# A change to a kernel

A Trainium2 kernel in Tile. Each change is traced through the code before it is run; then its result is given, and at the end why.

## The inputs

From the reference program:

~~~python
D_MODEL = 1024
BATCH = 1
SEQ = 256
DEPTH = 2
GRID_W = 64
CTX_LEN = 256
HEAD_DIM = 64
BLK = 128
WINDOW = 128
ROPE_THETA = 10000.0
EPS = 1e-6
NEG = -1e30
N_HEADS_A = 8
N_KV_A = 2
GROUP_A = N_HEADS_A // N_KV_A
N_HEADS_B = 8
N_KV_B = 2
GROUP_B = N_HEADS_B // N_KV_B
QA_W = N_HEADS_A * HEAD_DIM
KVA_W = N_KV_A * HEAD_DIM
QB_W = N_HEADS_B * HEAD_DIM
KVB_W = N_KV_B * HEAD_DIM
IN_AB = QA_W + 2 * KVA_W + QB_W + 2 * KVB_W
AB_SPLITS = (QA_W, QA_W + KVA_W, QA_W + 2 * KVA_W, QA_W + 2 * KVA_W + QB_W, QA_W + 2 * KVA_W + QB_W + KVB_W)
MIX_AB = QA_W + QB_W
N_HEADS_C = 8
DV_C = 2 * HEAD_DIM
IN_C = 3 * N_HEADS_C * DV_C
MIX_C = N_HEADS_C * DV_C
N_GROUPS = 4
EXPERTS_PER_GROUP = 8
N_EXPERTS = N_GROUPS * EXPERTS_PER_GROUP
TOP_K = 2
D_EXPERT = 512
N_EVEN = (DEPTH + 1) // 2
N_ODD = DEPTH // 2
DEPTH_2 = 1
CHUNK = 64
Q_BLOCK = 128
MIX_WIDTH = D_MODEL
CONV_CH = MIX_WIDTH // 2
CONV_K = 31
N_HEADS = 8
V_HEAD_DIM = (MIX_WIDTH - CONV_CH) // N_HEADS
def setup_inputs(seed=0):
    out = dict(first_inputs(seed))
    for name, value in second_inputs(seed + 1).items():
        if name != "x":
            out[name + "_2"] = value
    return out
def setup_inputs(seed=0):
    import zlib
    import numpy as np
    out = dict(_drawn_inputs(seed))
    spreads = {}
    factors = {'b_mod': 2.765,
     'norm_mix': 4.337,
     'qn_a': 8.0,
     'kn_a': 8.0,
     'sink_a': 8.0,
     'qn_b': 8.0,
     'kn_b': 8.0,
     'qn_c': 7.095,
     'kn_c': 8.0,
     'lam_c': 3.909,
     'subln_c': 4.886,
     'b_group': 5.686,
     'b_expert': 8.0,
     'b_ada_2': 4.264,
     'norm_mix_2': 8.0,
     'conv_b_2': 8.0,
     'conv_ln_g_2': 50.429,
     'conv_ln_b_2': 64.0,
     'q_a_norm_2': 8.0,
     'kv_a_norm_2': 8.0,
     'q_norm_2': 8.0,
     'k_norm_2': 8.0,
     'norm_ffn_2': 6.728,
     'b_group_2': 8.0,
     'b_expert_2': 32.544}
    for name, (base, spread) in spreads.items():
        noise = np.random.default_rng([zlib.crc32(name.encode()), seed]).standard_normal(out[name].shape)
        drawn = base * np.exp(spread * noise) if base else spread * noise
        out[name] = __import__('jax').numpy.asarray(drawn.astype(out[name].dtype))
    for name, factor in factors.items():
        out[name] = (out[name] * factor).astype(out[name].dtype)
    return out
~~~

## The kernel

This version passes the check below. Parts that the changes do not touch are left out, as marked.

~~~python
import itertools
import math
from contextlib import ExitStack, nullcontext
import numpy as np
import concourse.bass as bass
import concourse.tile as tile
from concourse import mybir
F32 = mybir.dt.float32
F32R = mybir.dt.float32r
I32 = mybir.dt.int32
AF = mybir.ActivationFunctionType
OP = mybir.AluOpType
AX = mybir.AxisListType
PSUM = bass.MemoryType.PSUM
D = 1024
NE = 32
# ... lines 17 to 21 left out
def _constants():
    p = np.arange(128)
    blocks, off = [], 0
    def add(name, a):
        nonlocal off
        a = np.asarray(a, np.float32)
        _CST[name] = (off, a.shape[1])
        blocks.append(a)
        off += a.shape[1]
    add("ident", np.eye(128))
    add("before", (p[:, None] < p[None, :]))
    add("ones", np.ones((128, 128)))
# ... lines 34 to 38 left out
    ang = np.concatenate([(pos // 64).astype(np.float32)[:, None] * inv,
                          (pos % 64).astype(np.float32)[:, None] * inv], axis=-1)
    for n, f in (("cos", np.cos), ("sin", np.sin)):
        t = f(ang.astype(np.float32)).reshape(2, 128, 32)
        add(n, np.concatenate([t[0], t[1]], axis=1))
# ... lines 44 to 49 left out
    return np.concatenate(blocks, axis=1)
_CONST = _constants()
_PACK = {}
def _pack(inputs):
    blocks, off = [], 0
    def add(name, a):
        nonlocal off
        _PACK[name] = (off, a.shape[1])
        blocks.append(a)
        off += a.shape[1]
    get = lambda name: np.asarray(inputs[name])
    same = lambda name: np.broadcast_to(get(name).reshape(1, -1), (128, get(name).size))
# ... lines 62 to 70 left out
    for m, (g, e) in enumerate(((get("b_group")[i], get("b_expert")[i]) for i in range(2))):
        add(f"br{m}", np.broadcast_to(np.concatenate([g, e])[None], (128, 36)))
    add("br2", np.concatenate([same("b_group_2"), same("b_expert_2")], axis=1))
    add("subln", get("subln_c").reshape(128, 1))
    taps = np.concatenate([get("conv_w_2")[0], get("conv_b_2"), get("conv_ln_g_2"), get("conv_ln_b_2")], axis=0)
    add("conv", taps.reshape(34, 4, 128).transpose(2, 1, 0).reshape(128, 136))
    add("ga", np.concatenate([get("q_a_norm_2")[0].reshape(2, 128), get("kv_a_norm_2")], axis=0).T)
    add("gn", np.concatenate([same("q_norm_2"), same("k_norm_2")], axis=1))
    return np.ascontiguousarray(np.concatenate(blocks, axis=1))
def _router(inputs):
    get = lambda name: np.asarray(inputs[name])
    cat = lambda n: np.concatenate([get("w_group" + n), get("w_expert" + n)], axis=2)
    w = np.concatenate([cat(""), cat("_2")], axis=0).reshape(3, 128, 8, 36)
    return np.concatenate([w, np.zeros((3, 128, 8, 28), np.float32)], axis=3).reshape(3, 128, 512)
TAGS = {"w": (2048, 7), "r": (2048, 1), "x": (2048, 8), "a4": (1024, 3), "a2": (512, 5), "j": (640, 5), "m2": (512, 2), "bc": (1024, 2)}
SMALL = {"sm": (32, 16), "sj": (32, 8), "sa": (4, 40), "sg": (1, 4)}
BANKS = {"S": 2, "PT": 2, "O": 1, "pj": 2, "acc": 1}
# ... lines 88 to 100 left out
class Experts:
    def __init__(self, net, mats, p, tag):
# ... lines 103 to 105 left out
        for i, w in enumerate(mats):
            n = w.shape[2]
            ev = w.rearrange("(q e) (p k) n -> q e p k n", e=2, p=128)
            per = min(2048 // n, ev.shape[3])
            for e in range(2):
                v = ev[p, e] if isinstance(p, int) else ev[bass.ds(p, 1), e].rearrange("o p k n -> p (o k) n")
                for k in range(0, v.shape[1], per):
                    todo[i, k // per, e] = v[:, k:k + per, :]
            self.W.append(lambda e, k, i=i, per=per: self.tile_((i, k // per, e))[:, k % per, :])
        self.todo = {at: todo[at] for at in sorted(todo)}
    def tile_(self, at):
        if at in self.todo:
            self.got[at] = self.net.load(self.todo.pop(at), self.tag())
        return self.got[at]
    def start(self, n=None):
        for at in list(self.todo)[:n]:
            self.tile_(at)
        return self.W
class Net:
    def __init__(self, tc, I, out, taps=None):
        self.tc, self.nc, self.I, self.out, self.taps = tc, tc.nc, I, out, taps or {}
# ... lines 127 to 129 left out
        self.cp = e(tc.tile_pool(name="const", bufs=1))
        self.tp = e(tc.tile_pool(name="tiles", bufs=1))
        self.pp = e(tc.tile_pool(name="ps", bufs=1, space=PSUM))
        self.dp = e(tc.tile_pool(name="dram", bufs=1, space=bass.MemoryType.DRAM))
# ... lines 134 to 141 left out
    def t(self, tag, cols=None):
        n, bufs = TAGS[tag]
        return self.tp.tile([128, n], F32, name=self.n(tag), tag=tag, bufs=bufs)[:, :cols or n]
    def sm(self, n, tag="sm", dt=F32):
        size, bufs = SMALL[tag]
        assert n <= size
        return self.tp.tile([128, size], dt, name=self.n(tag), tag=tag, bufs=bufs)[:, :n]
    def p(self, tag, cols=512):
        return self.pp.tile([128, 512], F32, name=self.n(tag), tag=tag, bufs=BANKS[tag])[:, :cols]
    def keep(self, n, name, dt=F32):
        return self.cp.tile([128, n], dt, name=name, tag=name)
    def load(self, src, tag="w"):
        r, c = src.shape[1], src.shape[2]
# ... lines 155 to 157 left out
    def c(self, name):
        o, n = _CST[name]
        return self.cst[:, o:o + n]
# ... lines 161 to 163 left out
    def copy(self, out, in_, eng=None):
        if eng is None:
            self.alt ^= 1
            eng = "va"[self.alt]
        if eng == "v":
            self.nc.vector.tensor_copy(out, in_)
        else:
            self.nc.scalar.activation(out, in_, AF.Copy)
    def affine(self, out, in_, scale, bias):
        self.alt ^= 1
        if self.alt:
            self.nc.vector.tensor_scalar(out, in_, scale, bias, op0=OP.mult, op1=OP.add)
        else:
            self.last_affine = self.nc.scalar.activation(out, in_, AF.Identity, bias=bias, scale=scale)
    def split(self, w, hi, lo):
        half = w.shape[1] * 5 // 8
        for a, eng in ((slice(0, half), self.nc.vector), (slice(half, w.shape[1]), self.nc.gpsimd)):
            self.copy(hi[:, a], w[:, a], "a")
            eng.tensor_tensor(lo[:, a], w[:, a], hi[:, a], op=OP.subtract)
        return hi, lo
    def split_weights(self, tiles, tags):
        part = lambda w, tag: self.t(tag).bitcast(F32R)[:, :w.shape[1] * w.shape[2]].rearrange(
            "p (r c) -> p r c", r=w.shape[1])
        return [self.split(w, part(w, "w"), part(w, tag)) for w, tag in zip(tiles, tags)]
    def product(self, out, a, b, first, last):
        terms = ((0, 0), (0, 1), (1, 0))[:2 * len(a) - 1]
        for i, (x, y) in enumerate(terms):
            self.nc.tensor.matmul(out, a[x], b[y], start=first and i == 0, stop=last and i == len(terms) - 1)
    def warm(self, n):
        if n:
            ps = self.p("acc")
            for _ in range(n):
                self.tc.keep_in_program_order(self.nc.tensor.matmul(ps, self.c("ident"), self.cst[:, 0:512], start=True, stop=True))
    def last_pe(self):
        return next(i for i in reversed(self.nc.cur_bb.bb.instructions) if i.engine == mybir.EngineType.PE)
    def rsqrt(self, out, ss, n, cols, tag="sm"):
        ms = self.sm(cols, tag)
        self.nc.vector.tensor_scalar(ms, ss, 1.0 / n, EPS, op0=OP.mult, op1=OP.add)
        self.nc.gpsimd.tensor_tensor(out, ms, self.neghalf[:, :cols], op=OP.pow)
    def setup(self):
        nc, I = self.nc, self.I
        self.cst = self.keep(_CONST.shape[1], "cst")
        self.xs = self.cp.tile([128, 4, D], F32, name="xs", tag="xs")
        self.pack = self.keep(I["pack"].shape[1], "pack")
# ... lines 208 to 213 left out
        self.cstat = self.cp.tile([128, 2, 8, 32], F32, name="cstat", tag="cstat")
        nc.vector.memset(self.cstat, 0.0)
        for name, m, col in (("c", 0, 0), ("c_ctx", 0, 1), ("c_2", 1, 0)):
            nc.scalar.activation(self.cstat[:, m, :, col], self.small(name), AF.Silu)
        self.modv = [self.dp.tile([2, 6 * D], F32, name=f"modv{m}", tag=f"modv{m}") for m in range(3)]
    def mods(self, m, wm, bm, which, groups, hooks=None):
        nc = self.nc
        v = wm.rearrange("(p k) n -> p k n", k=8)
        rows = 2 if which == 0 else 1
        for g in groups:
            cols = slice(g * 2048, (g + 1) * 2048)
            bias = self.t("m2")
            nc.gpsimd.memset(bias, 0.0)
            for r in range(rows):
                nc.gpsimd.dma_start(bias[r:r + 97:32], bm[cols].rearrange("(j n) -> j n", j=4))
            acc = self.p("acc")
            for k in range(8):
# ... lines 231 to 235 left out
                if k == 7:
                    row = self.t("m2")
                    nc.vector.tensor_tensor(row, acc, bias, op=OP.add)
                    if hooks is not None and g in hooks:
                        hooks[g](row)
                    for r in range(rows):
                        nc.gpsimd.dma_start(self.modv[m][r, cols].rearrange("(j n) -> j n", j=4), row[r:r + 97:32, :])
                yield
    def columns(self, t, row, rows):
        nc = self.nc
        ps = self.p("PT", 16 * rows).rearrange("p (k n) -> p k n", k=8)
        one = self.c("ident").rearrange("p (v h r) -> p h v r", v=2, h=2)
        for k, h in itertools.product(range(8), range(2)):
            nc.tensor.matmul(ps[64 * h:64 * h + 64, k, :], row[:, k:512:8], one[:, h, :, 0:rows],
                             start=(k == 0), stop=(k == 7), tile_position=(0, 64 * h))
        nc.vector.tensor_copy(t, ps.rearrange("p k (v r) -> p r v k", v=2))
    def mod_tile(self, name, rows):
        return self.cp.tile([128, rows, 2, 8], F32, name=name, tag=name)
    def gain(self, t, norm, rows):
        nc = self.nc
        g = self.small(norm).rearrange("p (o k) -> p o k", o=1).to_broadcast([128, rows, 8])
        nc.vector.scalar_tensor_tensor(t[:, :, 1], t[:, :, 1], 1.0, g, op0=OP.add, op1=OP.mult)
    def from_dram(self, t, m, v0, rows):
        for r in range(rows):
            self.nc.gpsimd.dma_start(t[:, r], self.modv[m][r, v0 * D:(v0 + 2) * D].rearrange("(v p k) -> p v k", v=2, k=8))
    def spread(self, t, row):
        self.nc.gpsimd.dma_start(t, row.rearrange("(o n) -> o n", o=1).to_broadcast([128, row.shape[0]]))
        return t
    def bcast(self, row):
        return self.spread(self.t("bc"), row)
    def make_hT(self, tiles, cols, split=False, parts=None, warm=0):
# ... lines 267 to 273 left out
        for i0 in range(0, len(tiles), 2):
            xn = [self.t("a4"), self.t("a4")]
            for i in range(2):
                ss, r = self.sm(1, "sa"), self.sm(1, "sa")
# ... lines 278 to 282 left out
                if parts:
                    self.copy(parts[0][:, i], xn[i], "a")
                    nc.gpsimd.tensor_tensor(parts[1][:, i], xn[i], parts[0][:, i], op=OP.subtract)
            col = cols[i0 // 2]
            for k0 in range(0, 8, 2):
                ps = self.p("PT" if k0 % 4 else "S").rearrange("p (k t) -> p k t", k=2)
                for k in range(2):
                    for i in range(2):
                        nc.tensor.transpose(ps[:, k, i * 128:(i + 1) * 128],
                                            xn[i][:, (k0 + k) * 128:(k0 + k + 1) * 128], self.c("ident"))
                at = [b[k0 // per][:, k0 % per:k0 % per + 2, i0 * 128:(i0 + 2) * 128] for b in hT]
                h = self.t("j", 512).rearrange("p (k t) -> p k t", k=2) if split else at[0]
                for k in range(2):
                    self.affine(h[:, k], ps[:, k], col[:, 1, k0 + k:k0 + k + 1], col[:, 0, k0 + k:k0 + k + 1])
                if split:
                    self.copy(at[0], h)
                    (nc.gpsimd if k0 % 4 else nc.vector).tensor_tensor(at[1], h, at[0], op=OP.subtract)
        part = lambda b, k: b[k // per][:, k % per, :]
        return lambda k: [part(b, k) for b in hT] if split else part(hT[0], k)
    def numerators(self, S, nk, f, sink=None):
        nc = self.nc
        P = self.t("a2", nk)
        mx, nb, den = (self.sm(1, "sa") for _ in range(3))
        nc.vector.tensor_reduce(mx, S, axis=AX.X, op=OP.max, negate=True)
        if sink is None:
            nc.vector.tensor_tensor(nb, mx, f, op=OP.mult)
        else:
            nc.vector.tensor_scalar(nb, mx, f, sink[1], op0=OP.mult, op1=OP.min)
        nc.scalar.activation(P, S, AF.Exp, bias=nb, scale=f, accum_out=den)
        if sink is not None:
            es = self.sm(1, "sa")
            nc.scalar.activation(es, nb, AF.Exp, bias=sink[0])
            nc.vector.tensor_tensor(den, den, es, op=OP.add)
        return P, den
    def probs(self, *args):
# ... lines 318 to 320 left out
        if self.ring % SC == 0:
            self.nc.scalar.activation(P, P, AF.Copy, scale=r)
# ... lines 323 to 325 left out
    def transpose_probs(self, P, PT, a):
        nkc = P.shape[1] // 128
        ps = self.p("PT", nkc * 128).rearrange("p (c q) -> p c q", c=nkc)
        for c in range(nkc):
            self.nc.tensor.transpose(ps[:, c, :], P[:, c * 128:(c + 1) * 128], self.c("ident"))
        self.ring += 1
        self.copy(PT[:, 0:nkc, a * 128:(a + 1) * 128], ps, "v" if self.ring % 4 == 0 else "a")
    def mixer_ab(self, cols, mods_first, mods0, mods1):
        nc, I = self.nc, self.I
# ... lines 335 to 340 left out
        def project(half, W, fill):
# ... lines 342 to 348 left out
            def turn(qk, t):
                tq = self.p("PT").rearrange("p (g t) -> p g t", g=4)
                for g in range(4):
                    nc.tensor.transpose(tq[:, g, :], qk[:, 2 * g:2 * g + 2], self.c("ident"))
                self.copy(q[:, :, t * 128:(t + 1) * 128], tq)
                tk = self.p("PT", 128)
                nc.tensor.transpose(tk, qk[:, 8:10], self.c("ident"))
                for v in range(2):
                    self.copy(kz[64 * v:64 * v + 64, v, t * 128:(t + 1) * 128], tk[64 * v:64 * v + 64])
            for t in range(4):
                ps = [self.p("pj"), self.p("pj", 256)]
# ... lines 360 to 373 left out
                ss, r = self.sm(10, "sj"), self.sm(10, "sj")
                nc.vector.tensor_reduce(ss, sq, axis=AX.X, op=OP.add)
# ... lines 376 to 380 left out
                if late:
                    turn(*late)
                late = (self.rope(sg, 10, t - 2) if t >= 2 else sg, t)
                fill(2)
            turn(*late)
            return q, kz, V
        def attend(half, q, kz, V, fill):
            if half:
                aT = self.t("x").rearrange("p (c r t) -> r p c t", c=4, r=2)
            else:
                aT = [self.t("bc").rearrange("p (c t) -> p c t", c=4) for _ in range(2)]
            for lat in range(2):
                nk = 512 if lat else 256
                for v in range(2):
                    for g0 in (0, 2):
                        pts = []
                        for g in (g0, g0 + 1):
                            h = 4 * v + g
                            PT = self.t("a4", nk * 2).rearrange("p (c q) -> p c q", q=256)
# ... lines 400 to 417 left out
                        self.copy(aT[lat][:, 2 * v + g0 // 2, :], o)
# ... lines 419 to 425 left out
        W = []
# ... lines 427 to 436 left out
        W = [chunk(1, i) for i in range(3)]
# ... lines 438 to 463 left out
    def out_steps(self, aT, W, tiles, gt, fill=None, n_fill=0):
        nc = self.nc
        W = self.split_weights(W, "xx")
        rows = 2 * len(W)
        at = [self.t("x", 512 * rows).bitcast(F32R).rearrange("p (i c t) -> i p c t", i=2, c=rows) for _ in aT]
        aT = [self.split(a, *b) for a, b in zip(aT, at)]
        for i, t in enumerate(tiles):
            for n in range(2):
                ps = self.p("pj")
                for k in range(rows):
                    self.product(ps, [a[:, k, i % 2 * 128:i % 2 * 128 + 128] for a in aT[i // 2]],
                                 [b[:, k % 2, n * 512:(n + 1) * 512] for b in W[k // 2]], k == 0, k == rows - 1)
# ... lines 476 to 482 left out
    def moe(self, m, tiles, gate_rows, cols, experts):
        nc = self.nc
        T = len(tiles)
        wr = self.t("j", 512).rearrange("p (k n) -> p k n", k=8)
        nc.scalar.dma_start(wr.rearrange("p k n -> p (k n)"), self.I["router"][m])
        br = self.small(f"br{m}")
        self.turn = -1
        self.cycle = ["w"] * TAGS["w"][1] + ["x"] * (TAGS["x"][1] - (T if T == 2 else 1)) + ["r"] * TAGS["r"][1]
        E = [experts(p, self.slot_tag) for p in range(16)]
        loads = ((e, at) for e in E for at in list(e.todo))
        def ahead(n):
            for e, at in itertools.islice(loads, n):
                e.tile_(at)
        ahead(7 if T == 4 else NA)
        if T == 2:
            hs = [self.t("x").bitcast(F32R).rearrange("p (t d) -> p t d", t=2) for _ in range(2)]
        else:
            rows = [self.t("x").rearrange("p (t d) -> p t d", t=2) for _ in range(T // 2)]
            hd = self.dp.tile([T * 128, D], F32, name=f"hd{m}", tag=f"hd{m}")
        hT = self.make_hT(tiles, cols, parts=hs if T == 2 else None, warm=WA[m])
        h = lambda t: [a[:, t] for a in hs]
        gates = [self.bcast(self.modv[m][r, 5 * D:6 * D]) for r in gate_rows]
        with self.tc.high_priority():
            lT = self.p("O", T * 128)
            for k in range(8):
                e = k % 2
                nc.tensor.matmul(lT[64 * e:64 * e + 64], wr[:, k, :], hT(k), start=(k == e), stop=(k == 6 + e),
                                 tile_position=(0, 64 * e))
            ls = self.t("a2", T * 128)
            half = T * 64
            self.copy(ls[:, :half], lT[:, :half], "v")
            self.copy(ls[:, half:], lT[:, half:], "a")
            lg = self.p("pj", T * 36).rearrange("p (t n) -> p t n", t=T)
# ... lines 516 to 522 stand in the diff
                    for k0 in (0, 4):
                        ps = self.p("PT" if k0 else "S").rearrange("p (k q) -> p k q", k=4)
                        for k in range(4):
# ... lines 526 to 574 stand in the diff
        f = lambda a: a[:, :T * n].rearrange("p (t n) -> p t n", t=T)
        b = lambda a: a[:, :T].rearrange("p (t o) -> p t o", o=1).to_broadcast([128, T, n])
        io = self.c("iota")[:, :n].rearrange("p (o n) -> p o n", o=1).to_broadcast([128, T, n])
        nc.vector.tensor_tensor(f(eq), v, b(mx), op=OP.is_equal)
        nc.vector.scalar_tensor_tensor(f(c), f(eq), -256.0, io, op0=OP.mult, op1=OP.add)
        nc.vector.tensor_reduce(mn[:, :T], f(c), axis=AX.X, op=OP.min)
        nc.vector.tensor_tensor(f(oh), f(c), b(mn), op=OP.is_equal)
        return f(oh)
    def route(self, m, T, lg, br):
        nc = self.nc
        v3 = lambda a, n: a[:, :T * n].rearrange("p (t n) -> p t n", t=T)
        bt = lambda a, n: a[:, :T].rearrange("p (t o) -> p t o", o=1).to_broadcast([128, T, n])
        L = self.cp.tile([128, T, 36], F32, name=f"L{m}", tag="L")
        nc.vector.tensor_tensor(L, lg, br.rearrange("p (o n) -> p o n", o=1).to_broadcast([128, T, 36]), op=OP.add)
        gl, el = L[:, :, 0:4], L[:, :, 4:36].rearrange("p t (g j) -> p t g j", g=4)
        gm = self.sm(T)
# ... lines 591 to 597 stand in the diff
        le, le2 = self.sm(T * 8), self.sm(T * 8)
        nc.vector.tensor_reduce(v3(le, 8), sel.rearrange("p t (g j) -> p t j g", g=4), axis=AX.X, op=OP.add)
        m1, m2 = self.sm(T), self.sm(T)
        nc.vector.tensor_reduce(m1, v3(le, 8), axis=AX.X, op=OP.max)
        o1 = self.first_of(T, 8, v3(le, 8), m1)
        nc.vector.scalar_tensor_tensor(v3(le2, 8), o1, -3e38, v3(le, 8), op0=OP.mult, op1=OP.add)
        nc.vector.tensor_reduce(m2, v3(le2, 8), axis=AX.X, op=OP.max)
        o2 = self.first_of(T, 8, v3(le2, 8), m2)
        for w, o in enumerate((o1, o2)):
            nc.vector.tensor_tensor(r4(R[:, w]), goh4, o.rearrange("p t (a j) -> p t a j", a=1).to_broadcast([128, T, 4, 8]),
                                    op=OP.mult)
        M = self.t("j", T * 32).rearrange("p (t e) -> p t e", t=T)
        nc.vector.tensor_tensor(M, R[:, 0], R[:, 1], op=OP.add)
        rank = self.p("O", T * 32).rearrange("p (t e) -> p t e", t=T)
        nc.tensor.matmul(rank, self.c("before"), M, start=True, stop=False)
        nc.tensor.matmul(rank[:, 1], self.c("ones"), M[:, 0], start=False, stop=T == 2)
        last = M[:, 0]
        if T == 4:
            C = self.t("j", 64).rearrange("p (t e) -> p t e", t=2)
            nc.vector.tensor_tensor(C[:, 0], M[:, 0], M[:, 1], op=OP.add)
# ... lines 618 to 623 stand in the diff
        rank2, base2, pay = (self.cp.tile([128, T * 2], F32, name=f"{n}{m}", tag=n) for n in ("rank2", "base2", "pay"))
        self.rank2, self.base2, self.pay = rank2, base2, pay
        def chosen(dst, src):
            junk = both(self.t("j", T * 64))
            nc.vector.tensor_tensor(junk, R, src, op=OP.mult)
            nc.vector.tensor_reduce(dst.rearrange("p (w t) -> p w t", w=2), junk, axis=AX.X, op=OP.add)
        chosen(base2, row("ekey"))
        K, key = self.t("j", T * 32).rearrange("p (t e) -> p t e", t=T), self.sm(T * 2)
        nc.vector.tensor_scalar(K, rank, float(CAP), BIG, op0=OP.is_ge, op1=OP.mult)
        nc.vector.tensor_tensor(K, K, rank, op=OP.add)
        chosen(key, each(K))
        nc.vector.tensor_tensor(key, key, base2, op=OP.add)
        kp = self.cp.tile([128, T * 2, 16], F32, name=f"kp{m}", tag="kp")
# ... lines 637 to 650 stand in the diff
            nc.vector.tensor_tensor(e2, m2, m1, op=OP.subtract)
            nc.scalar.activation(e2, e2, AF.Exp)
            nc.vector.tensor_reduce(gp, v3(ge, 4), axis=AX.X, op=OP.add)
            nc.vector.tensor_scalar(den, e2, 1.0, None, op0=OP.add)
# ... lines 655 to 664 stand in the diff
        for i in range(n):
            nc.vector.tensor_scalar(oh[:, i], self.c("iota")[:, 0:CAP], float(CAP * r), self.rank2[:, i:i + 1],
                                    op0=OP.add, op1=OP.is_equal)
        token = self.c("token")[:, :T].rearrange("p (w t o) -> p w t o", w=1, o=1).to_broadcast([128, 2, T, NE])
        weight = self.pay.rearrange("p (w t o) -> p w t o", w=2, o=1).to_broadcast([128, 2, T, NE])
        st = self.p("pj", 32).rearrange("p (v q) -> p v q", v=2)
        for v, by in enumerate((token, weight)):
            rv = self.t("j", n * NE)
            nc.vector.tensor_tensor(rv.rearrange("p (w t e) -> p w t e", w=2, t=T), R.rearrange("p (w t) e -> p w t e", w=2), by,
                                    op=OP.mult)
            rv = rv.rearrange("p (i q a) -> p i a q", i=n, a=2)
            for a in range(2):
                for i in range(n):
                    nc.tensor.matmul(st[64 * a:64 * a + 64, v], oh[:, i], rv[:, i, a], start=v == i == 0,
# ... lines 679 to 692 stand in the diff
            for k in range(4 // n):
                for t in range(T):
                    for i in range(2):
# ... lines 696 to 705 stand in the diff
        nc, tc = self.nc, self.tc
        W1, W3, W2 = weights
        FF = 512 if m < 2 else 256
        nk = FF // 128
        def up(W):
            ph = self.p("pj", FF)
            for n, (k, e) in enumerate(sorted(itertools.product(range(8), range(2)), key=lambda q: q[::-1] if lean else q)):
                nc.tensor.matmul(ph[64 * e:64 * e + 64, :], xT(k, e), W(e, k),
                                 start=(k == 0), stop=(k == 7), tile_position=(0, 64 * e))
                if n % FILL == FILL - 1:
                    fill()
            return ph
        p1 = up(W1)
        s, a = self.t("a2", FF), self.t("a2", FF)
        nc.scalar.activation(s, p1, AF.Silu)
        p3 = up(W3)
        nc.vector.tensor_tensor(a.rearrange("p (k q) -> p q k", k=nk), s.rearrange("p (q k) -> p q k", k=nk),
                                p3.rearrange("p (q k) -> p q k", k=nk), op=OP.mult)
        fill()
        fill()
        pa = self.p("O", FF).rearrange("p (k s) -> p k s", k=nk)
        for k in range(nk):
            nc.tensor.transpose(pa[:, k, :], a[:, k * 128:(k + 1) * 128], self.c("ident"))
        aT = self.t("a2", FF).rearrange("p (k s) -> p k s", k=nk)
        self.copy(aT, pa)
        back = self.t("a2", T * 128).bitcast(F32R)
        for t in range(T):
            nc.vector.tensor_scalar(back[:, t * 128:(t + 1) * 128], self.c("iota"), 128.0 * t, slot[:, 0:1],
# ... lines 734 to 737 left out
        py = [self.p("PT"), self.p("PT")]
# ... lines 739 to 743 left out
        for n in range(2):
            hi, lo = parts[n]
            nc.scalar.activation(hi, py[n], AF.Copy, scale=slot[:, 1:2])
            nc.vector.scalar_tensor_tensor(lo, py[n], slot[:, 1:2], hi, op0=OP.mult, op1=OP.subtract)
        def combine():
            for t, (x, gate) in enumerate(add):
                for n in range(2):
# ... lines 751 to 753 left out
                    tmp, xn = self.t("m2"), x[:, n * 512:(n + 1) * 512]
                    nc.vector.tensor_tensor(tmp, po, gate[:, n * 512:(n + 1) * 512], op=OP.mult)
                    (nc.vector if n and (DVA or last) else nc.gpsimd).tensor_tensor(xn, xn, tmp, op=OP.add)
                    yield
        return combine()
    def rest(self, m, T, inputs, over, experts, add):
        nc, tc = self.nc, self.tc
        most = nc.values_load(over[0:1, 0:1], min_val=0, max_val=128 * T)
        with tc.If(most > CAP):
            for r in range(1, 128 * T // CAP):
                with tc.If(most > CAP * r):
                    kc = self.cp.tile([128, 2 * T], F32, name=self.n("kc"), tag="kc")
                    self.round_keys(kc, T, r)
                    R = self.t("j", 2 * T * NE).rearrange("p (i e) -> p i e", e=NE)
                    for i in range(2 * T):
                        nc.vector.tensor_scalar(R[:, i], self.c("ekey"), self.base2[:, i:i + 1], None, op0=OP.is_equal)
                    slot = self.cp.tile([128, 16, 2], F32, name=self.n("sr"), tag="slot_r")
                    self.slots(T, R, r, slot)
                    with tc.For_i(0, 16, 1) as p:
                        sl = self.sm(2)
                        nc.vector.tensor_copy(sl, slot[:, bass.ds(p, 1), :].rearrange("p o v -> p (o v)"))
                        run(self.pair(m, T, inputs(sl, kc), experts(p, lambda: "r").W, sl, add, lambda: None, lean=True))
                        nc.vector.tensor_scalar(kc, kc, -2.0 * CAP, None, op0=OP.add)
    def round_keys(self, kc, T, r):
        nc = self.nc
        g, l = self.sm(2 * T), self.sm(2 * T)
# ... lines 780 to 785 left out
    def slot_tag(self):
        self.turn = (self.turn + 1) % len(self.cycle)
        return self.cycle[self.turn]
    def experts(self, names, l):
        return lambda p, tag: Experts(self, [self.I[n][l] for n in names], p, tag)
    def mixer_c(self, col_lat, col_ctx, mods):
        nc, I = self.nc, self.I
# ... lines 793 to 800 left out
        pr, le = self.t("j", 128).rearrange("p (a e) -> p a e", a=2), self.sm(2)
        nc.vector.tensor_tensor(pr, lp[:, 0:4:2, :], lp[:, 1:4:2, :], op=OP.mult)
        nc.vector.tensor_reduce(le, pr, axis=AX.X, op=OP.add)
# ... lines 804 to 813 left out
        def project_v(raw, more, fill):
            V = self.t("x").rearrange("p (t n) -> p t n", t=4)
            W = self.split_weights(raw, "ww")
            raw = more and more()
            for t in range(4):
                ps = self.p("pj")
# ... lines 820 to 823 left out
                self.copy(V[:, t, :], ps)
                fill(1)
            return V, raw
        def project_qk(u, raw, more, fill):
# ... lines 828 to 831 left out
            W = self.split_weights(raw, "ww")
            raw = more and more()
            late = None
            def turn(x, t):
                tp = self.p("PT").rearrange("p (h t) -> p h t", h=4)
                k0 = x.shape[1] // 2 - 2
                for h in range(x.shape[1] // 2):
                    nc.tensor.transpose(tp[:, h, :], x[:, 2 * h:2 * h + 2], self.c("ident"))
                self.copy(kT[:, :, t * 128:(t + 1) * 128], tp[:, k0:k0 + 2])
                for c in range(k0):
                    self.copy(qT[64 * c:64 * c + 64, :, c, (t - 2) * 128:(t - 1) * 128], tp[64 * c:64 * c + 64, 0:2])
            for t in range(4):
                ch0 = 1 if t < 2 else 0
                n = 2 - ch0
                ps = self.p("pj")
# ... lines 847 to 850 left out
                if late:
                    turn(*late)
# ... lines 853 to 858 left out
                ss, r = self.sm(4 * n, "sj"), self.sm(4 * n, "sj")
                nc.vector.tensor_reduce(ss, sq, axis=AX.X, op=OP.add)
# ... lines 861 to 869 left out
            turn(*late)
            return (kT, qT), raw
        def attend(u, qk, V, aT, fill, hook=lambda n: None):
# ... lines 873 to 877 left out
            def turn(h, O, r):
                for a in range(2):
                    nc.vector.tensor_scalar(O[:, a, :], O[:, a, :], r[:, a:a + 1], None, op0=OP.mult)
                tp = self.p("PT", 256)
                for a in range(2):
                    nc.tensor.transpose(tp[:, a * 128:(a + 1) * 128], O[:, a, :], self.c("ident"))
                nc.scalar.activation(aT[:, u % 2 * 2 + h, :], tp, AF.Copy, scale=sub)
            def weigh(h, a):
                A, d = self.numerators(S_of(h, 0, a), 512, Fq[:, 2 * u + h, 0, a:a + 1])
                P, f = self.numerators(S_of(h, 1, a), 512, Fq[:, 2 * u + h, 1, a:a + 1])
                nc.vector.reciprocal(r1[h][:, a:a + 1], d)
                nc.vector.reciprocal(f, f)
                nc.vector.tensor_scalar(f, f, d, nlam, op0=OP.mult, op1=OP.mult)
                nc.vector.scalar_tensor_tensor(A, P, f, A, op0=OP.mult, op1=OP.add)
                return A
            def values(h):
# ... lines 894 to 898 left out
                O = self.t("m2", 256).rearrange("p (a e) -> p a e", a=2)
                ss, r = self.sm(2, "sa"), self.sm(2, "sa")
                for a in range(2):
                    nc.scalar.activation(O[:, a, :], o[:, a, :], AF.Square, scale=r1[h][:, a:a + 1],
# ... lines 903 to 907 left out
            r1 = [self.sm(2, "sa") for _ in range(2)]
            PT = [self.t("a4").rearrange("p (c q) -> p c q", c=4) for _ in range(2)]
            A0 = weigh(0, 0)
            A1 = weigh(0, 1)
            self.transpose_probs(A0, PT[0], 0)
            A0 = weigh(1, 0)
            self.transpose_probs(A1, PT[0], 1)
            fill(1)
            A1 = weigh(1, 1)
# ... lines 917 to 921 left out
            turn(*late)
            late = values(1)
            hook(H[1])
            turn(*late)
# ... lines 926 to 929 left out
        aT = [self.t("bc").rearrange("p (c t) -> p c t", c=4) for _ in range(2)]
# ... lines 931 to 942 left out
        W = [self.load(wo[:, k:k + 2, :]) for k in (0, 2, 4)]
# ... lines 944 to 956 left out
    def mixer_2(self, col):
        nc, I = self.nc, self.I
# ... lines 959 to 965 left out
        hT = self.make_hT([2, 3], [col], warm=WM)
        wq = self.load(I["w_q_b_2"][0].rearrange("(k p) n -> p k n", p=128), "r")
        wkv = self.load(I["w_kv_b_2"][0].rearrange("(k p) n -> p k n", p=128), "bc")[:, 0, :]
# ... lines 969 to 980 left out
        warm = self.sm(1, "sa")
# ... lines 982 to 986 left out
        def conv_project(c):
            ps = self.p("pj").rearrange("p (g t) -> p g t", g=2)
# ... lines 989 to 1002 left out
        def on_vector(acc, u, w, b, j, first):
            if first:
# ... lines 1005 to 1007 left out
        def on_others(acc, u, w, b, j, first):
            if first:
                nc.scalar.activation(acc, u, AF.Identity, scale=w, bias=b if j == 0 else 0.0)
            else:
                pr = self.t("m2", 256)
                nc.scalar.activation(pr, u, AF.Copy, scale=w)
# ... lines 1014 to 1020 left out
        def down(t):
            ps = self.p("pj", 416)
# ... lines 1023 to 1026 left out
            ss, r, sq, cn = self.sm(2, "sj"), self.sm(2, "sj"), self.t("j"), self.t("j")
# ... lines 1028 to 1032 left out
            nc.scalar.activation(cn[:, 0:256], ps[:, 0:256], AF.Copy, scale=r[:, 0:1])
            nc.scalar.activation(cn[:, 256:384], ps[:, 256:384], AF.Copy, scale=r[:, 1:2])
            kg = self.sm(32, "sj")
# ... lines 1036 to 1039 left out
            for c in range(3):
                nc.tensor.transpose(tp[:, c, :], cn[:, c * 128:(c + 1) * 128], self.c("ident"))
            for c in range(3):
                nc.scalar.activation(cT[:, c, t * 128:(t + 1) * 128], tp[:, c, :], AF.Copy, scale=ga[:, c:c + 1])
        def up(t):
# ... lines 1045 to 1051 left out
            q = self.t("a4").rearrange("p (h e) -> p h e", h=8)
            nc.gpsimd.memset(q[:, :, 96:128], 0.0)
            ss, r = self.sm(8, "sj"), self.sm(8, "sj")
            for n in range(2):
# ... lines 1056 to 1060 left out
                nc.vector.tensor_reduce(ss[:, 4 * n:4 * n + 4], sq, axis=AX.X, op=OP.add)
# ... lines 1062 to 1064 left out
            kk = self.t("a4").rearrange("p (h e) -> p h e", h=8)
            nc.gpsimd.memset(kk[:, :, 96:128], 0.0)
            ss, r = self.sm(8, "sj"), self.sm(8, "sj")
            for n in range(2):
# ... lines 1069 to 1075 left out
                nc.vector.tensor_reduce(ss[:, 4 * n:4 * n + 4], sq, axis=AX.X, op=OP.add)
# ... lines 1077 to 1082 left out
            for src, dst in ((kk, kT), (q, qT)):
                for h0 in (0, 4):
                    tp = self.p("PT").rearrange("p (h t) -> p h t", h=4)
                    for h in range(4):
                        nc.tensor.transpose(tp[:, h, :], src[:, h0 + h, :], self.c("ident"))
                    self.copy(dst[:, h0:h0 + 4, t * 128:(t + 1) * 128], tp)
# ... lines 1089 to 1098 left out
        for h0 in range(0, 8, 2):
            pts = []
            for h in (h0, h0 + 1):
                S, P = self.p("S", 384), self.t("a2", 384)
                mx, nb, den = (self.sm(2, "sa") for _ in range(3))
# ... lines 1104 to 1107 left out
                for a in range(2):
                    nc.vector.tensor_reduce(mx[:, a:a + 1], S[:, parts[a]], axis=AX.X, op=OP.max, negate=True)
                nc.vector.tensor_tensor(nb, mx, Fq[:, h], op=OP.mult)
                for a in range(2):
                    nc.scalar.activation(P[:, parts[a]], S[:, parts[a]], AF.Exp, bias=nb[:, a:a + 1],
                                         scale=Fq[:, h, a:a + 1], accum_out=den[:, a:a + 1])
# ... lines 1114 to 1117 left out
                for c in range(3):
                    nc.tensor.transpose(pt[:, c * 128:(c + 1) * 128], P[:, c * 128:(c + 1) * 128], self.c("ident"))
                PT = self.t("a4", 384)
                self.copy(PT, pt, "a")
# ... lines 1122 to 1129 left out
            self.copy(aT[:, 4 + h0 // 2, :], o, "a")
# ... lines 1131 to 1133 left out
        po = [self.p(b) for b in ("pj", "pj", "acc", "O")]
        def project_out(t, n, k0):
            for k in range(k0, k0 + 4):
# ... lines 1137 to 1140 left out
        for t in range(2):
            ps = self.p("S")
            for c in range(4):
                nc.tensor.transpose(ps[:, c * 128:(c + 1) * 128], DW[:, c, t * 128:(t + 1) * 128], self.c("ident"))
            st, mv, r = self.sm(6), self.sm(2), self.sm(1)
# ... lines 1146 to 1148 left out
            xh = self.t("a2")
            nc.vector.tensor_scalar(xh, ps, mv[:, 0:1], r, op0=OP.subtract, op1=OP.mult)
            pt = self.p("PT").rearrange("p (c t) -> p c t", c=4)
            for c in range(4):
                nc.tensor.transpose(pt[:, c, :], xh[:, c * 128:(c + 1) * 128], self.c("ident"))
            for c in range(4):
                nc.scalar.activation(aT[:, c, t * 128:(t + 1) * 128], pt[:, c, :], AF.Silu,
                                     scale=cw[:, c, 32:33], bias=cw[:, c, 33:34])
# ... lines 1157 to 1163 left out
    def rope16(self, out, x, cos, sin, t, heads):
        nc = self.nc
        U = self.t("j", heads * 32).rearrange("p (h a e) -> p h a e", h=heads, a=2)
        W = self.t("j", heads * 32).rearrange("p (h a e) -> p h a e", h=heads, a=2)
# ... lines 1168 to 1173 left out
    def positions(self):
        nc, I = self.nc, self.I
        pi = self.keep(2, "pos_i", I32)
        nc.scalar.dma_start(pi, I["positions_2"][0].rearrange("(t p) -> p t", p=128))
        pf = self.sm(2)
        nc.vector.tensor_copy(pf, pi)
        ang, k, r = self.sm(32), self.sm(32), self.sm(32)
# ... lines 1181 to 1187 left out
        rest = 2 * math.pi
        for bits in (8, 18, 28, 40):
            part = math.floor(rest * 2.0 ** bits) / 2.0 ** bits if bits < 40 else rest
            rest -= part
# ... lines 1192 to 1194 left out
        for nme, shift in (("cos2", math.pi / 2), ("sin2", 0.0)):
            t = self.cp.tile([128, 2, 16], F32, name=nme, tag=nme)
            y, g = self.sm(32), self.sm(32)
# ... lines 1198 to 1204 left out
def build(tc, I, out, taps=None):
# ... lines 1206 to 1221 left out
    n.moe(0, [0, 1, 2, 3], [1, 0], [c1b[:, 1], c1b[:, 0]], n.experts(("w1", "w3", "w2"), 0))
# ... lines 1223 to 1243 left out
    arrays, I = {}, {}
# ... lines 1245 to 1247 left out
        I[name] = nc.dram_tensor(f"in_{name}_dram", a.shape, mybir.dt.from_np(a.dtype), kind="ExternalInput").ap()
# ... lines 1249 to 1253 left out
~~~

## The check

Each version is built for the chip and then run in the instruction-level simulator with its race detector on. The run must end, and the outputs must be finite and agree with the reference within bounds. A version can fail by a data race, a semaphore race, a deadlock, NaN or inf, wrong values, a read of memory that it has not written, or a refusal by the build. The simulator fills memory that was never written with NaN and refuses most reads of bytes that still belong to an earlier tile. Tile gives a tile its slot at its first write; tiles of one tag take their slots in the order in which the code first writes them, while other ready work may be reordered; a deadlock over slots is found when the kernel is built.

## Change 1, to the kernel above

~~~diff
--- before.py
+++ after.py
@@ -516,7 +516,7 @@
             for i in range(T):
                 nc.tensor.matmul(lg[:, i, :], ls[:, i * 128:(i + 1) * 128], self.c("fold"), start=True, stop=True)
             self.warm(WB_[m])
-            kp, table = self.route(m, T, lg, br)
+            kp, over, weigh, table = self.route(m, T, lg, br)
             self.warm(WD[m])
             if T > 2:
                 for i in range(T):
@@ -526,49 +526,56 @@
                             nc.tensor.transpose(ps[:, k, :], hT(k0 + k)[:, i * 128:(i + 1) * 128], self.c("ident"))
                         self.copy(rows[i // 2][:, i % 2, k0 * 128:(k0 + 4) * 128].rearrange("p (k q) -> p k q", k=4), ps, "a")
                     nc.scalar.dma_start(hd[i * 128:(i + 1) * 128], rows[i // 2][:, i % 2])
-                over = table()
+                weigh()
+                table()
                 xg = self.t("x").rearrange("p (b d) -> p b d", b=2)
                 nc.gpsimd.memset(xg, 0.0)
         ahead(TAGS["x"][1] - T - (0 if T == 4 else NA - 7))
         col = cols[0] if T == 2 else None
-        def gather_rows(slot, b):
+        def gather_rows(slot, out):
             at = self.sm(1, "sg", I32)
             nc.vector.tensor_copy(at, slot)
-            nc.gpsimd.indirect_dma_start(out=xg[:, b], out_offset=None, in_=hd[:], in_offset=bass.IndirectOffsetOnAxis(ap=at, axis=0),
+            nc.gpsimd.indirect_dma_start(out=out, out_offset=None, in_=hd[:], in_offset=bass.IndirectOffsetOnAxis(ap=at, axis=0),
                                          bounds_check=T * 128 - 1, oob_is_err=False)
-        def turn(b):
+        def turn(rows):
             xT = self.t("a4").rearrange("p (k s) -> p k s", k=8)
             for k0 in (0, 4):
                 ps = self.p("acc").rearrange("p (k s) -> p k s", k=4)
                 for k in range(4):
-                    nc.tensor.transpose(ps[:, k], xg[:, b, (k0 + k) * 128:(k0 + k + 1) * 128], self.c("ident"))
+                    nc.tensor.transpose(ps[:, k], rows[:, (k0 + k) * 128:(k0 + k + 1) * 128], self.c("ident"))
                 self.copy(xT[:, k0:k0 + 4], ps, "a" if k0 else "v")
             return lambda k, e: xT[:, k, e * 64:e * 64 + 64]
         if T == 2:
             pairs = lambda p: self.gather(T, h, [lambda j, q=q: kp[:, j, q:q + 1] for q in (p, p + 1)], col)
-            xT = pairs(0)
-            over = table()
+            oh = self.one_hots(T, [lambda j, q=q: kp[:, j, q:q + 1] for q in (0, 1)], "bc")
+            weigh()
             inputs = lambda sl, kc: self.gather(T, h, [lambda j: kc[:, j:j + 1]], col)[0]
         else:
             for p in range(2):
-                gather_rows(self.slot[:, p, 0:1], p)
-            xT = {0: turn(0)}
+                gather_rows(self.slot[:, p, 0:1], xg[:, p])
             def inputs(sl, kc):
-                gather_rows(sl[:, 0:1], 0)
-                return turn(0)
+                rows = self.t("a4")
+                nc.gpsimd.memset(rows, 0.0)
+                gather_rows(sl[:, 0:1], rows)
+                return turn(rows)
         add = [(self.xs[:, t], gates[i // 2]) for i, t in enumerate(tiles)]
+        self.rest(m, T, inputs, over, experts, add)
+        if T == 2:
+            xT = self.gather(T, h, None, col, oh)
+            table()
+        else:
+            xT = {0: turn(xg[:, 0])}
         done = iter(())
         for p in range(16):
             if T == 2 and p and p % 2 == 0:
                 xT = pairs(p)
             if T > 2:
                 if p + 2 < 16:
-                    gather_rows(self.slot[:, p + 2, 0:1], p % 2)
+                    gather_rows(self.slot[:, p + 2, 0:1], xg[:, p % 2])
                 if p + 1 < 16:
-                    xT[p + 1] = turn((p + 1) % 2)
+                    xT[p + 1] = turn(xg[:, (p + 1) % 2])
             done = self.pair(m, T, xT[p % 2 if T == 2 else p], E[p].start(), self.slot[:, p], add, lambda: next(done, None), last=p == 15)
         run(done)
-        self.rest(m, T, inputs, over, experts, add)
     def first_of(self, T, n, v, mx):
         nc = self.nc
         eq, c, mn, oh = (self.sm(T * n) for _ in range(4))
@@ -591,7 +598,7 @@
         nc.vector.tensor_reduce(gm, gl, axis=AX.X, op=OP.max)
         goh = self.first_of(T, 4, gl, gm)
         goh4 = goh.rearrange("p t (g o) -> p t g o", o=1).to_broadcast([128, T, 4, 8])
-        R = self.t("a2", T * 64).rearrange("p (w t e) -> p w t e", w=2, t=T)
+        R = self.t("m2", T * 64).rearrange("p (w t e) -> p w t e", w=2, t=T)
         r4 = lambda a: a.rearrange("p t (g j) -> p t g j", g=4)
         sel = self.t("j", T * 32).rearrange("p (t e) -> p t e", t=T)
         nc.vector.tensor_tensor(r4(sel), el, goh4, op=OP.mult)
@@ -618,6 +625,12 @@
             nc.vector.tensor_tensor(C[:, 1], C[:, 0], M[:, 2], op=OP.add)
             nc.tensor.matmul(rank[:, 2:4], self.c("ones"), C, start=False, stop=True)
             last = C[:, 1]
+        cnt, mx = self.p("pj", 32), self.sm(1)
+        nc.tensor.matmul(cnt, self.c("ones"), last, start=True, stop=False)
+        nc.tensor.matmul(cnt, self.c("ones"), M[:, T - 1], start=False, stop=True)
+        nc.vector.tensor_reduce(mx, cnt, axis=AX.X, op=OP.max)
+        over = self.cp.tile([128, 1], I32, name=f"over{m}", tag=f"over{m}")
+        nc.vector.tensor_copy(over, mx)
         both = lambda a: a.rearrange("p (w t e) -> p w t e", w=2, t=T)
         row = lambda n: self.c(n).rearrange("p (w t e) -> p w t e", w=1, t=1).to_broadcast([128, 2, T, NE])
         each = lambda a: a.rearrange("p (w t) e -> p w t e", w=1).to_broadcast([128, 2, T, NE])
@@ -637,14 +650,8 @@
         nc.vector.tensor_tensor(kp, key.rearrange("p (a o) -> p a o", o=1).to_broadcast([128, T * 2, 16]),
                                 self.c("pair").rearrange("p (o e) -> p o e", o=1).to_broadcast([128, T * 2, 16]),
                                 op=OP.subtract)
-        def table():
+        def weigh():
             chosen(rank2, each(rank))
-            cnt, mx = self.p("pj", 32), self.sm(1)
-            nc.tensor.matmul(cnt, self.c("ones"), last, start=True, stop=False)
-            nc.tensor.matmul(cnt, self.c("ones"), M[:, T - 1], start=False, stop=True)
-            nc.vector.tensor_reduce(mx, cnt, axis=AX.X, op=OP.max)
-            over = self.cp.tile([128, 1], I32, name=f"over{m}", tag=f"over{m}")
-            nc.vector.tensor_copy(over, mx)
             gs, ge, gp, e2, den = self.sm(T * 4), self.sm(T * 4), self.sm(T), self.sm(T), self.sm(T)
             nc.vector.tensor_tensor(v3(gs, 4), gl, bt(gm, 4), op=OP.subtract)
             nc.scalar.activation(ge, gs, AF.Exp)
@@ -655,10 +662,10 @@
             nc.vector.tensor_tensor(den, den, gp, op=OP.mult)
             nc.vector.reciprocal(pay[:, 0:T], den)
             nc.vector.tensor_tensor(pay[:, T:2 * T], pay[:, 0:T], e2, op=OP.mult)
+        def table():
             self.slot = self.cp.tile([128, 16, 2], F32, name=f"slot{m}", tag="slot")
             self.slots(T, R.rearrange("p w t e -> p (w t) e"), 0, self.slot)
-            return over
-        return kp, table
+        return kp, over, weigh, table
     def slots(self, T, R, r, slot):
         nc, n = self.nc, 2 * T
         oh = self.t("a2", n * CAP).rearrange("p (i s) -> p i s", i=n)
@@ -679,14 +686,19 @@
                                      stop=v == 1 and i == n - 1, tile_position=(0, 64 * a))
         nc.vector.tensor_scalar(slot[:, :, 0], st[:, 0], -1.0, None, op0=OP.add)
         nc.vector.tensor_copy(slot[:, :, 1], st[:, 1])
-    def gather(self, T, h, keys, col=None):
+    def one_hots(self, T, keys, tag=None):
         nc, n = self.nc, len(keys)
-        oh = self.t("a4" if T * n > 4 else "a2", T * n * 128).bitcast(F32R).rearrange("p (t s) -> p t s", t=T)
+        oh = self.t(tag or ("a4" if T * n > 4 else "a2"), T * n * 128).bitcast(F32R).rearrange("p (t s) -> p t s", t=T)
         for t in range(T):
             for i, key in enumerate(keys):
                 o = oh[:, t, i * 128:(i + 1) * 128]
                 nc.vector.tensor_scalar(o, self.c("iota"), key(t), None, op0=OP.is_equal)
                 nc.vector.scalar_tensor_tensor(o, self.c("iota"), key(T + t), o, op0=OP.is_equal, op1=OP.add)
+        return oh
+    def gather(self, T, h, keys, col, first=None):
+        nc = self.nc
+        oh = self.one_hots(T, keys) if first is None else first
+        n = oh.shape[2] // 128
         xT = [self.t("a4" if n > 1 else "a2", n * 512).rearrange("p (k s) -> p k s", k=4) for _ in range(2)]
         for k0 in range(0, 8, 4 // n):
             px = self.p("S").rearrange("p (k s) -> p k s", k=4 // n)
@@ -696,10 +708,11 @@
                         nc.tensor.matmul(px[:, k, :], h(t)[i][:, (k0 + k) * 128:(k0 + k + 1) * 128], oh[:, t],
                                          start=t == i == 0, stop=t == T - 1 and i == 1)
             out = xT[k0 // 4][:, k0 % 4:k0 % 4 + 4 // n]
-            if col is None:
-                self.copy(out, px)
-            else:
-                for k in range(4 // n):
+            for k in range(4 // n):
+                if first is not None:
+                    nc.scalar.activation(out[:, k], px[:, k], AF.Identity, bias=col[:, 0, k0 + k:k0 + k + 1],
+                                         scale=col[:, 1, k0 + k:k0 + k + 1])
+                else:
                     self.affine(out[:, k], px[:, k], col[:, 1, k0 + k:k0 + k + 1], col[:, 0, k0 + k:k0 + k + 1])
         return [lambda k, e, i=i: xT[k // 4][:, k % 4, i * 128 + e * 64:i * 128 + e * 64 + 64] for i in range(n)]
     def pair(self, m, T, xT, weights, slot, add, fill, lean=False, last=False):
~~~

### Trace

1. Inventory, in diff order.
 - `moe`, route call: unpacks four values. With T = 4, `weigh()` then `table()` run where `table()` alone ran.
 - `gather_rows` and `turn` take an AP instead of an index into `xg` (tag "x").
 - T = 2: the first one-hots go to tag "bc", then `weigh()`. `pairs(0)` and `table()` move behind `rest`.
 - T = 4: `inputs` takes a fresh "a4" tile, memsets it and gathers into it; `xT = {0: ...}` moves behind `rest`.
 - `self.rest(...)` moves from after the pair loop to before it.
 - `route`: R moves from "a2" to "m2". The `cnt`/`mx`/`over` block (bank "pj") moves up to just after the rank matmuls. `table` is split into `weigh` and `table`.
 - `gather` is split into `one_hots` and `gather`; the affine for the first pair always runs on ScalarE.

2. Moved count block: does everything it reads exist? It sits after `last = C[:, 1]`, and with T = 2 `last = M[:, 0]`. M is written by `nc.vector.tensor_tensor(M, R[:, 0], R[:, 1], ...)`, and C[:, 1] = M0+M1+M2. Adding M[:, T-1] gives the full count for T = 4 (M0..M3) and for T = 2 (M0+M1). The operands are SBUF f32, the output is a [128,32] PSUM tile, and the reduce is on VectorE. All are legal.

3. PSUM slots at that point. `lg` holds one of two "pj" banks until `L` is formed early in `route`; `cnt` takes the other or the freed one. `rank` holds "O" (1 bank). "O" is next needed by `pa` in `pair`, and the last reader of `rank` is `chosen(rank2, each(rank))`. That line is now in `weigh`, which is called before `rest` on both branches, so "O" is released before the first pair inside the If. Had it stayed in `table`, T = 2 would have kept "O" across the conditional. The two-matmul chain of `cnt` starts with `start=True`, which clears the bits over its own bank. The Trainium skill states that this clearing covers the whole 2 KiB bank on the quadrants written; no other open group is in that bank.

4. What does `rest` read, and is each item written before it?
 - `over`: cp tile written in `route`.
 - `self.base2`: written by `chosen(base2, row("ekey"))` in `route`.
 - `self.rank2` and `self.pay`, read in `slots`: both written in `weigh`.
 - `slot`: a local tile under "slot_r", filled by `self.slots(T, R, r, slot)` with the local R in "j".
 - `self.slot`: not read in `rest`.
 - `kc`: from `round_keys`; its body is left out in part. Its arguments are unchanged, and its source may be base2 and rank2 or similar, all ready by then.
 - `add`: list built before the call. For T = 4, `hd` is written before; for T = 2, `hs` is written in `make_hT`.
 Nothing is read ahead of its writer in the printed lines.

5. Which tiles now stay live across the If, and does any tag run out?
 T = 2: R ("m2", 2·64 = 128 of 512 columns) lives to `table()` after `rest`. "m2" has 2 slots. The pair inside `rest` takes `tmp = self.t("m2")`, one at a time, from the second slot; each is released after the add into `xn`. With R on one slot the other still cycles, only more slowly. Could a suspended `mods` generator hold an "m2" `bias` too? It would also hold "acc" (one bank), which `self.warm` needs in `moe`, so the two could hardly be live together before the change either.

6. "a2", 5 slots, during `rest` with T = 2: R has left it. A lean pair takes one-hot 1, xT 2, s 1 and a 1 = 5. `aT` follows once the one-hot and the xT tiles are read out, and `back` after that. Had R stayed in "a2", 4 slots would remain for oh, two xT, s and a. The up-projections read both xT before `a` is written, so the move to "m2" removes this pressure.

7. "bc", 2 slots of 1024. With T = 2, `add` indexes `gates[i // 2]`, so one gate is used; the T = 2 call sites are left out. The one-hots are 2·2·128 = 512 columns in the second slot, fully written for t = 0,1 and i = 0,1 and held until `gather(..., oh)`. Does a pair inside `rest` want "bc"? The printed lines of `pair` use a2, m2, pj, O and PT. The tags of `parts` stand in lines left out, and T = 4 already fills both "bc" slots with gates while running the same `pair`, so a "bc" request there would have starved. That closes it.

8. "a4", 3 slots. T = 4 in `rest`: `rows` and xT = 2, with no other a4 held because `turn(xg[:, 0])` now follows `rest`. `rows` is freed after eight transposes. In the main loop xT[p], xT[p+1] and the rest are as before. T = 2: the two xT of the first pair (n = 2, 1024 columns each) are written after `rest`; inside `rest` n = 1 uses "a2".

9. Weight prefetch. T = 4: `ahead(7)` fills "w", then `ahead(8 - 4 - 0)` puts 4 in "x". T = 2: NA + (8 - 2 - (NA - 7)) = 13 loads = 7 "w" + 6 "x", and with the two `hs` that is 8 "x" slots. The cycle reaches "r" only at load 14 (T = 2: 7+6) or 15 (T = 4: 7+7), so the single "r" slot is not held by a prefetched expert when `rest` loads through `lambda: "r"`. No prefetched tile blocks the loop, and `slot_tag` is untouched by `rest`.

10. `inputs` for T = 4: the memset of all 1024 columns on GpSimd precedes the indirect gather, which skips index -1 by `oob_is_err=False`. Empty rows are zero, not NaN. Both write the same tile, so Tile orders them by its tracked accesses. The Trainium skill warns that consecutive Pool instructions are no barrier between the Q7 cores; the dependency here is a tracked write-after-write on which Tile places the wait. The `xg` gathers issued earlier write other bytes.

11. Main loop, T = 4: p = 0 issues the gather for slot 2 into xg[:, 0] after `turn(xg[:, 0])` has read it, then turns xg[:, 1]. p = 7: gather 9 into xg[:, 1], turn xg[:, 0] for 8. p = 15: neither branch runs. Parity matches the old code. T = 2: p = 0 uses the early gather, p = 1 xT[1], p = 2 `pairs(2)`, up to p = 15.

12. `gather`: with `first`, n = 256·1//128 = 2, and oh[:, t] is 256 wide against px[:, k] of [128, 256]. Without it, n follows the keys. All callers give a `col`, so dropping `col is None` loses nothing. The ScalarE affine reads PSUM and writes SBUF f32 with [128,1] operands, which is legal. `kp` is not rewritten by `rest` (`kc` is separate), so `pairs(p)` afterwards still sees it.

13. Do the results change in meaning? `rest` adds into `self.xs` earlier, but the expert inputs come from `hs`/`hd`, formed before. The sum differs only in order. `table()` after `rest` uses R, rank2 and pay, none of them overwritten by `rest`; `self.slot` is a different tag from "slot_r".

14. Weighing. The riskiest new access is R in "m2" kept across the conditional while pairs inside it draw `tmp` from the same two slots; one free slot and the release of each `tmp` close it. Next is the one-hot tile in "bc", closed by T = 4 filling that tag itself. What remains open is in left-out lines (the tags of `parts`, the T = 2 call sites). No fault follows from the printed lines, so the forecast is a pass.

Verdict before the run: it passes the check (chance of passing: 82 in 100).

### Result

The version deadlocked.

~~~text
DeadlockException: Deadlock detected!
Tile w_2718_11529 (needed by I-11530, InstDMACopy from kernel.py::156) is waiting for a slot of tag 'w' of pool 'tiles' (bufs=7); all of that tag's slots are held by w_2481_10470, w_2482_10472, w_2483_10474, w_2484_10476, w_2485_10478, w_2486_10480, w_2487_10482.
Tile x_2725_11543 (needed by I-11544, InstDMACopy from kernel.py::156) is waiting for a slot of tag 'x' of pool 'tiles' (bufs=8); all of that tag's slots are held by x_2488_10484, x_2489_10485, x_2537_10635, x_2538_10637, x_2539_10639, x_2540_10641, x_2541_10643, x_2542_10645.
Tile bc_3289_13828 (needed by I-13829, InstDMACopy from kernel.py::156) is waiting for a slot of tag 'bc' of pool 'tiles' (bufs=2); all of that tag's slots are held by bc_2504_10539, bc_2543_10647.
Tile m2_2591_10896 (needed by I-10687, BassTileConditionalBlock from kernel.py::775) is waiting for a slot of tag 'm2' of pool 'tiles' (bufs=2); only 1 of that tag's slots is held (by m2_2514_10574), but this control-flow block can't start until as many are free as its body uses.
If the tiles on a line above must be live at the same time, raise bufs= for their tag or give some of them another tag.
  line 1263, in kernel: with tile.TileContext(nc, schedule_with_timeline_sim=True) as tc:
~~~

## Trying a fix

The `m2` line is the root. `m2_2591_10896` belongs to the conditional block I-10687, whose body uses both `m2` slots; `m2_2514_10574` holds one, and the block needs its slots free before it starts. With T = 2, `route` now writes R under "m2", and `table()`, the last reader of R, stands behind `self.rest(...)`. R cannot be released before the block, and the block cannot start before R is released. Step 5 let the other slot cycle; the block does not. The `w`, `x` and `bc` lines are followers: prefetched weights, `hs`, the gate and the early one-hots await code after the block. A repair can end R before `rest`. Calling `table()` after `weigh()`, as T = 4 does, needs no new space, unlike a kept tile or a third slot.

~~~diff
--- before.py
+++ after.py
@@ -550,4 +550,5 @@
             oh = self.one_hots(T, [lambda j, q=q: kp[:, j, q:q + 1] for q in (0, 1)], "bc")
             weigh()
+            table()
             inputs = lambda sl, kc: self.gather(T, h, [lambda j: kc[:, j:j + 1]], col)[0]
         else:
@@ -563,5 +564,4 @@
         if T == 2:
             xT = self.gather(T, h, None, col, oh)
-            table()
         else:
             xT = {0: turn(xg[:, 0])}
~~~

`slots` reads R, `rank2` and `pay`, all written by then, and fills the kept `self.slot`, whose tag differs from "slot_r". R then leaves "m2" before the block, so both slots can be free. The one-hots still hold "bc" across the block; T = 4 holds two gates there, so the body likely asks for none. Left-out tags or a fault behind the deadlock remain possible, but no new tile or space is added, so a pass is expected. Chance of passing: 86 in 100.

The patched version passed the check.

The run confirms that with `table()` ahead of `rest` the block gets its slots and the check passes; the patched version was not run on a chip. It cures the fault, giving up only the T = 2 deferral of `table()` behind `rest`; `rest` still precedes the pair loop and R stays in "m2". The forecast's guess at left-out tags met no objection.

## Why change 1 failed

A Tile `If` is scheduled as one discrete unit, and by the message's own rule it needs as many slots of a tag free as its body uses. Releases inside the body cannot help it to start. Before the change, `rest` ran last, after `table()` on both branches, so R had no reader behind the block; R also stood in "a2".

On a chip. The build stops while the instructions are being ordered, so no program exists and nothing reaches a chip.

The trace in hindsight. Step 5 went wrong: "each is released after the add into `xn`. With R on one slot the other still cycles, only more slowly." It assumed that tiles inside `tc.If` take slots one at a time as in straight code. What would have shown the fault is printed: in `combine`, `self.t("m2")` is taken as `tmp` for two tiles and two halves, four requests in each pair on the two slots of `"m2": (512, 2)`, while R is live across `self.rest(...)`. Step 14 named this access as the riskiest and closed it with the same false line.

Step 6 is right that R leaves "a2"; the slot that R takes in "m2" instead is the one that the block lacks. Step 7 on "bc" and step 9's count of prefetched loads hold.

To carry over. When a tile that the body does not use comes to live across a conditional block, by a move of the block or of a reader, or comes under another tag there, check for each tag in which the body first writes tiles whether the slots left by tiles live across the block cover all that the body needs for them, since it must have them free before it starts.
